# A change to a kernel

A Trainium2 kernel in raw Bass for eight cores. Each change is traced through the code before it is run; then its result is given, and at the end why.

## The inputs

From the reference program:

~~~python
D_MODEL = 1024
BATCH = 4
SEQ = 8192
DEPTH = 1
GLA_HEADS = 4
GLA_DV = D_MODEL // GLA_HEADS
GLA_DK = GLA_DV // 2
GLA_RANK = 16
GLA_TAU = 16.0
GLA_CHUNK = 64
SWA_HD = 64
SWA_HEADS = D_MODEL // SWA_HD
SWA_KV_HEADS = 2
SWA_WINDOW = 128
ROPE_DIM = SWA_HD // 4
ROPE_THETA = 500000.0
D_FF = 2816
CONV_W = 3
N_BRANCH = 2
LN_EPS = 1e-5
RMS_EPS = 1e-6
ALPHA = (2.0 * DEPTH) ** 0.25
BETA = (8.0 * DEPTH) ** -0.25
N_MOD = 6
SPLITS = (
    GLA_HEADS * GLA_DK,
    GLA_HEADS * GLA_DK,
    GLA_HEADS * GLA_DV,
    GLA_HEADS * GLA_DV,
    GLA_RANK,
    SWA_HEADS * SWA_HD,
    SWA_KV_HEADS * SWA_HD,
    SWA_KV_HEADS * SWA_HD,
    N_BRANCH * D_MODEL,
)
D_IN = sum(SPLITS)
SPLIT_POINTS = tuple(int(v) for v in np.cumsum(SPLITS)[:-1])
def setup_inputs(seed: int = 0) -> dict:
    key = jax.random.key(seed)
    ks = jax.random.split(key, 20)
    f32 = jnp.float32
    L, D = DEPTH, D_MODEL
    nrm = lambda k, shape, s: jax.random.normal(k, shape, f32) * s
    return {
        "x": nrm(ks[0], (BATCH, SEQ, D), 1.0),
        "c": nrm(ks[1], (BATCH, D), 1.0),
        "positions": jnp.broadcast_to(jnp.arange(SEQ, dtype=jnp.int32), (BATCH, SEQ)),
        "w_ada": nrm(ks[2], (L, D, N_MOD * D), 0.5 * D ** -0.5),
        "b_ada": nrm(ks[3], (L, N_MOD * D), 0.01),
        "w_in": nrm(ks[4], (L, D, D_IN), D ** -0.5),
        "gla_w_lr": nrm(ks[5], (L, GLA_RANK, GLA_HEADS * GLA_DK), GLA_RANK ** -0.5),
        "gla_b_lr": nrm(ks[6], (L, GLA_HEADS * GLA_DK), 0.01),
        "gla_norm_g": 1.0 + nrm(ks[7], (L, GLA_DV), 0.01),
        "swa_sinks": nrm(ks[8], (L, SWA_HEADS), 1.0),
        "w_o": nrm(ks[9], (L, D, D), BETA * D ** -0.5),
        "ln1_g": 1.0 + nrm(ks[10], (L, D), 0.01),
        "ln1_b": nrm(ks[11], (L, D), 0.01),
        "w_up": nrm(ks[12], (L, D, 2 * D_FF), D ** -0.5),
        "conv_w": nrm(ks[13], (L, CONV_W, 2 * D_FF), CONV_W ** -0.5),
        "conv_b": nrm(ks[14], (L, 2 * D_FF), 0.01),
        "w_down": nrm(ks[15], (L, D_FF, D), BETA * D_FF ** -0.5),
        "ln2_g": 1.0 + nrm(ks[16], (L, D), 0.01),
        "ln2_b": nrm(ks[17], (L, D), 0.01),
    }
~~~

## The kernel

This version passes the check below. Parts that the changes do not touch are left out, as marked.

~~~python
import numpy as np
from contextlib import ExitStack
import concourse.bass as bass
import concourse.mybir as mybir
from concourse.bass_utils import run_bass_kernel_spmd
F32 = mybir.dt.float32
BF16 = mybir.dt.bfloat16
I32 = mybir.dt.int32
AF = mybir.ActivationFunctionType
ALU = mybir.AluOpType
D = 1024
KC = 8
# ... lines 13 to 22 left out
NPRE = 31
NSUB = 33
NTILE = 8
GROUPS = [list(range(i, min(i + 4, NPRE))) for i in range(0, NPRE, 4)]
NG = len(GROUPS)
ROWS = {0: (0, 1, 2, 3), 1: (4, 5, 6, 7), 2: (8, 9, 10), 3: (11,)}
SBUF_BASE = 16512
SBUF_END = 229344
class Sig:
    def __init__(self, nc, st, name):
        self.sem = st.enter_context(nc.semaphore(name))
# ... lines 34 to 39 left out
    def landed(self, *event):
        self.n += 16
        self.value[event] = self.n
        return 16
    def of(self, *event):
        return self.value[event] if self.counted else 1
# ... lines 46 to 51 left out
class Region:
    def __init__(self, nc, start, end):
        self.nc, self.at, self.end = nc, start, end
    def put(self, name, shape, dt=F32):
        size = int(np.prod(shape[1:])) * (2 if dt == BF16 else 4)
        start = self.at
        self.at = (start + size + 31) // 32 * 32
        assert self.at <= self.end, (name, self.at, self.end)
        return self.nc.alloc_sbuf_tensor_at(name, list(shape), dt, offset=start)
# ... lines 61 to 84 left out
POOL_PRE = [("ln0", "b", 0), ("ln", "n", 0), ("ln", "n", 1), ("ln", "n", 2), ("ln", "n", 3), ("casts", "g", 0)]
def mix_steps(step):
    out = []
    for s in range(NSUB):
# ... lines 89 to 101 stand in the diff
POOL_STEP = [("kv", "s", 0), ("ln1", "w", 0), ("ln", "n", 0), ("qb", "s", 1), ("D", "s", 0), ("y", "t", 0), ("ga", "s", 1)]
PE_JOIN = {("v", 0, 0): [("GT", 0, 0)], ("v", 0, 1): [("GT", 0, 1)], ("qb", 0, 0): [("S", 0, 0), ("GT", 0, 2)], ("qb", 0, 1): [("S", 0, 1), ("GT", 0, 3)],
           ("D", 0, 0): [("S", 0, 2)], ("q", 0, 0): [("S", 0, 3)]}
ACT_JOIN = {("z", 0, 0): [("GT", 0, 0)], ("v", 0, 1): [("S", 0, 0)], ("qb", 0, 0): [("GT", 0, 2), ("S", 0, 1)], ("qb", 0, 1): [("S", 0, 2)],
# ... lines 106 to 110 left out
def joined(order, places):
    out = []
    for unit in order:
        out.append(unit)
# ... lines 115 to 124 stand in the diff
            ("sc", LAST, 3), ("o", LAST, 0), ("fst", 0, 1), ("pv", LAST, 0), ("fxT", 0, 1), ("fst", 0, 2), ("pt", LAST, 1), ("fst", 0, 3), ("fxT", 0, 3), ("pv", LAST, 1),
            ("fhalo", 0, 2), ("fedge", 0, 0), ("fup", 0, 0), ("fup", 0, 1), ("fup", 0, 2), ("wo", LAST, 0), ("wo", LAST, 1), ("ln1", LAST, 0), ("fup", 0, 3),
            ("fup", 0, 4)]
POOL_TURN = [("finit", 0, 0), ("fst", -1, 0), ("ln1", PREV, 0), ("fst", 0, 0), ("fst", 0, 1), ("fst", 0, 2), ("fst", 0, 3), ("y", LAST, 0), ("fup", 0, 0),
# ... lines 129 to 153 left out
def build():
# ... lines 155 to 185 left out
    with st:
        def sig(name):
            return Sig(nc, st, name)
# ... lines 189 to 198 left out
        ident_bf = Region(nc, ident_at, SBUF_END).put("ident_bf", [128, 128], BF16)
# ... lines 200 to 212 left out
        modcol = creg.put("modcol", [128, 2, KC])
# ... lines 214 to 217 left out
        kT = creg.put("kT", [128, 2, 128], BF16)
# ... lines 219 to 237 left out
        r2 = Region(nc, p2_at, c_start)
        zt = r2.put("zt", [128, 512])
        qtm_at = r2.at
        qtm = r2.put("qtm", [128, 16, 64], BF16)
        late_at = r2.at
        ln_bc = r2.put("ln_bc", [128, 2, D])
        P = r2.put("P", [128, 16, 128], BF16)
# ... lines 245 to 249 left out
        xn = r2.put("xn", [128, D], BF16)
        hT0 = r2.put("hT0", [128, KC, 128], BF16)
        E1 = r2.put("E1", [128, 512])
        E2 = r2.put("E2", [128, 512])
        hTs = [hT0, r2.put("hT1", [128, KC, 128], BF16)]
        acc_at = r2.at
# ... lines 256 to 263 stand in the diff
        kqT = r2.put("kqT", [128, 8, 128], BF16)
        va = [r2.put("va0", [128, D], BF16), va1]
        qT = r2.put("qT", [128, 8, 128], BF16)
        sq = r2.put("sq", [128, 256], BF16)
        r2.at += 512
        RA = r2.put("RA", [128, D], BF16)
        SB = r2.put("SB", [128, D], BF16)
# ... lines 271 to 274 left out
        tb_at = r2.at
        tb = r2.put("tb", [128, D])
        ktm = r2.put("ktm", [128, 128], BF16)
        ybf = Region(nc, p2_at, early_end).put("ybf", [128, D], BF16)
        yT = Region(nc, qtm_at, early_end).put("yT", [128, KC, 128], BF16)
        gate1 = Region(nc, gate1_at, c_start).put("gate1", [128, D])
        stage = [ya, tb]
        r0 = Region(nc, w_o_at, w_o_at + 16384)
        rowb = [r0.put("rowb%d" % i, [1, 512]) for i in range(2)]
        lraP = r0.put("lraP", [17, 512])
        kTM = r0.put("kTM", [128, 4, 512], BF16)
        r1 = Region(nc, p2_at, early_end)
        pt_ = [r1.put("pt%d" % i, [128, 512]) for i in range(2)]
# ... lines 288 to 293 left out
        hTp = r1.put("hTp", [128, KC, 512], BF16)
        G = r1.put("G", [128, 4, D])
        sc1row = Region(nc, late_at, early_end).put("sc1row", [128, D])
        GT = Region(nc, late_at + 4096, early_end).put("GT", [128, 4, KC, 128], BF16)
# ... lines 298 to 301 left out
        al.at = p2_at + 2048
        posi = al.put("posi", [128, NSUB + 1], I32)
        al.at = p2_at + 4096
# ... lines 305 to 317 left out
        r3.at = early_end
# ... lines 319 to 322 left out
        h2T = r3.put("h2T", [128, KC, 512], BF16)
        assert r3.at == acc_at
        acc = [r3.put("acc%d" % i, [128, 512]) for i in range(5)]
# ... lines 326 to 329 left out
        r3.at = c_start
# ... lines 331 to 349 left out
        PE_MIX, ACT_MIX, DVE_MIX, POOL_MIX = (joined([("xT", 0, 0)] + mix_steps(step), places) for step, places in (
            (PE_STEP, PE_JOIN), (ACT_STEP, ACT_JOIN), (DVE_STEP, DVE_JOIN), (POOL_STEP, POOL_JOIN)))
# ... lines 352 to 359 left out
        for name, i, a in PE_MIX:
            if name == "fup":
                acc_uses += [("up", i, a, 0), ("up", i, a, 1)]
            elif name == "fdown":
                acc_uses += [("down", i, a)]
        aidx = {key: i for i, key in enumerate(acc_uses)}
# ... lines 366 to 371 stand in the diff
        d_x = [sig("d_x%d" % i) for i in range(4)]
        d_xo = [sig("d_xo%d" % i) for i in range(4)]
        d_stage = [sig("d_stage%d" % i) for i in range(2)]
        d_wup = [sig("d_wup%d" % i) for i in range(11)]
        d_wdn = [sig("d_wdn%d" % i) for i in range(3)]
        d_xa = [sig("d_xa%d" % i) for i in range(2)]
# ... lines 378 to 387 stand in the diff
                "cp", "m", "AT", "U", "ein", "qm", "km", "PT", "den", "tb", "tb2", "ya", "RA", "x", "h2T", "halo", "edge", "acc", "dn"))
        g_init, g_rstd, g_wo, g_ktm, g_qtm, g_T, g_RA, g_y, g_aff, g_init3, g_edge, g_f, g_out = (
            sig("g_" + n) for n in ("init", "rstd", "wo", "ktm", "qtm", "T", "RA", "y", "aff", "init3", "edge", "f", "out"))
# ... lines 391 to 405 left out
        def sync_program(sy):
            def const(s, dst, src):
                sy.dma_start(out=dst, in_=src).then_inc(s.sem, s.landed())
            def load_x(m):
                src = x_main[m * 128:(m + 1) * 128, :] if m >= 0 else x_pre[(m + NPRE) * 128:(m + NPRE + 1) * 128, :]
                if m >= 4:
                    sy.wait_ge(d_xo[xslot(m - 4)].sem, d_xo[xslot(m - 4)].of(m - 4))
                elif m - 4 >= -NPRE:
                    sy.wait_ge(a_xn.sem, a_xn.of(m - 4))
                sy.dma_start(out=xr[xslot(m)][:, :], in_=src).then_inc(d_x[xslot(m)].sem, d_x[xslot(m)].landed(m))
            def load_rowb(i):
                v, hh = ADA[i]
                sy.dma_start(out=rowb[i % 2][:, :], in_=b_ada_d[:, v * D + hh * 512:v * D + hh * 512 + 512]).then_inc(
                    d_rowb[i % 2].sem, d_rowb[i % 2].landed(i))
            def row(i):
                v, hh = ADA[i]
                sy.wait_ge(v_row.sem, v_row.of(i))
                sy.dma_start(out=s_rows[v:v + 1, hh * 512:hh * 512 + 512], in_=rowb[i % 2][:, :]).then_inc(
                    d_rowo[i % 2].sem, d_rowo[i % 2].landed(i))
                if i + 2 < 12:
                    sy.wait_ge(d_rowo[i % 2].sem, d_rowo[i % 2].of(i))
# ... lines 427 to 450 left out
            for i in range(2):
                sy.wait_ge(d_rowo[i].sem, d_rowo[i].of(10 + i))
            const(d_sh1, sh1row[:, :], s_rows[0:1, :].partition_broadcast(128))
            sy.wait_ge(v_kout.sem, v_kout.of(NG - 1, 3))
            const(d_sc1, sc1row[:, :], s_rows[1:2, :].partition_broadcast(128))
            sy.wait_ge(p_pre.sem, p_pre.of("GT", 3))
            sy.wait_ge(v_Gb.sem, v_Gb.of(3))
            const(d_gate1, gate1[:, :], s_rows[2:3, :].partition_broadcast(128))
            for kc in range(KC):
                if kc >= 2:
                    sy.wait_ge(g_wo.sem, g_wo.of(kc - 2))
                sy.dma_start(out=stage[kc % 2][:, :], in_=w_o_d[kc * 128:(kc + 1) * 128, :]).then_inc(d_stage[kc % 2].sem, d_stage[kc % 2].landed(kc))
            sy.wait_ge(p_pre.sem, p_pre.of("S", 3))
            for i in range(2):
                sy.dma_start(out=ln_bc[:, i, :], in_=ln_rows_d[i:i + 1, :].partition_broadcast(128)).then_inc(d_lnbc.sem, d_lnbc.landed(i))
            def store_x1(t):
                sy.wait_ge(g_aff.sem, g_aff.of(t))
                sy.dma_start(out=s_x1[t * 128:(t + 1) * 128, :], in_=xr[xslot(t)][:, :]).then_inc(d_xo[xslot(t)].sem, d_xo[xslot(t)].landed(t))
            def load_up(j0, j1):
                for j in range(j0, j1):
                    key = up_key[j]
                    sy.wait_ge(p_mix.sem, p_mix.of(key[0], LAST, key[1]))
                    sy.dma_start(out=w_up[j][:, :, :], in_=s_up.rearrange("(k p) c -> p k c", p=128)[:, :, j * 512:(j + 1) * 512]).then_inc(
                        d_wup[j].sem, d_wup[j].landed())
            def load_down(i):
                k0, k1 = ((0, 8), (8, 16), (16, 22))[i]
                sy.dma_start(out=w_down[:, k0:k1, :], in_=s_down.rearrange("(k p) c -> p k c", p=128)[:, k0:k1, :]).then_inc(d_wdn[i].sem, d_wdn[i].landed())
            def load_xa(i, s):
                k = lidx3[("ln", i, s)]
                if k >= 2:
                    sy.wait_ge(a_xn.sem, a_xn.of(*ln3s[k - 2][1:]))
                r0 = 128 + i * 512 + s * 128 if i >= 0 else 0
                if k < 2:
                    t = (NSUB - 4, NSUB - 3)[k]
                    sy.wait_ge(d_xo[xslot(t)].sem, d_xo[xslot(t)].of(t))
                sy.wait_ge(d_xo[xslot(r0 // 128)].sem, d_xo[xslot(r0 // 128)].of(r0 // 128))
                sy.dma_start(out=xas[k % 2][:, :], in_=s_x1[r0:r0 + 128, :]).then_inc(d_xa[k % 2].sem, d_xa[k % 2].landed(i, s))
            def load_xb(i, s):
                k = 4 * i + s
                if k >= 2:
                    u = k - 2
                    sy.wait_ge(d_out[k % 2].sem, d_out[k % 2].of(u // 4, u % 4))
                else:
                    t = (LAST, PREV)[k]
# ... lines 495 to 506 stand in the diff
            load_xa(0, 0)
            sy.wait_ge(v_ropeq.sem, v_ropeq.of(LAST, 1))
            sy.wait_ge(p_mix.sem, p_mix.of("z", LAST))
            with nc.allow_non_contiguous_dma("1024 values"):
                for v in range(2):
                    sy.dma_start(out=mod3[:, v, :], in_=cols(s_rows[3 + v:4 + v, :])).then_inc(d_mod3.sem, d_mod3.landed(v))
            for n, (dst, src) in enumerate(((cw[:, :, :], cw_col_d.rearrange("p (a b) -> p a b", a=3)), (cb[:, :], cb_col_d[:, :]), (flag3[:, :], flag_d[:, :]))):
                sy.dma_start(out=dst, in_=src).then_inc(d_c3.sem, d_c3.landed(n))
# ... lines 515 to 521 left out
            sy.wait_ge(d_cast_down.sem, d_cast_down.of(10))
            sy.wait_ge(p_mix.sem, p_mix.of("wo", LAST, 1))
# ... lines 524 to 527 left out
            for n, (dst, src) in enumerate(((gate2[:, :], s_rows[5:6, :].partition_broadcast(128)), (ln3[:, 0, :], ln_rows_d[2:3, :].partition_broadcast(128)),
                                            (ln3[:, 1, :], ln_rows_d[3:4, :].partition_broadcast(128)))):
                sy.dma_start(out=dst, in_=src).then_inc(d_late.sem, d_late.landed(n))
# ... lines 531 to 534 left out
            for name, i, a in FFN:
# ... lines 536 to 539 left out
                elif name == "fb":
                    sy.wait_ge(g_out.sem, g_out.of(i, a))
                    k = 4 * i + a
                    sy.dma_start(out=out_d[k * 128:(k + 1) * 128, :], in_=xbs[k % 2][:, :]).then_inc(d_out[k % 2].sem, d_out[k % 2].landed(i, a))
                    if k + 2 < 4 * NTILE:
                        load_xb((k + 2) // 4, (k + 2) % 4)
            for k in (4 * NTILE - 2, 4 * NTILE - 1):
                sy.wait_ge(d_out[k % 2].sem, d_out[k % 2].of(k // 4, k % 4))
        def tensor_program(te):
            rings = {"a": (0, 1, 2, 3), "k": (4, 5, 6, 7), "proj": (1, 2, 3), "up": (0, 1, 2, 3), "down": (4, 5), "xt": (6, 7)}
            turn, freed = {}, {}
            def take(ring, use, s, *event):
                if type(ring) is int:
                    b = ring
                else:
                    i = turn.get(ring, 0)
                    turn[ring] = i + 1
                    b = rings[ring][i % len(rings[ring])]
                if b in freed:
                    s0, event0 = freed[b]
                    te.wait_ge(s0.sem, s0.of(*event0))
                freed[b] = (s, event)
                bank_of[use] = b
                return banks[b]
            def done(m, s, *event):
                m.then_inc(s.sem, s.up(*event))
# ... lines 566 to 571 left out
            def pre_xT(g, i):
                n = len(GROUPS[g])
                bkb = take("a", ("pxT", g, i), a_hTp if i % 2 == 0 else v_hTp, g, i)[:, :].bitcast(BF16)
                if i == 0:
                    te.wait_ge(a_xn.sem, a_xn.of(GROUPS[g][-1] - NPRE))
# ... lines 577 to 581 left out
            def pre_lra(g, a):
# ... lines 583 to 586 left out
                te.wait_ge(a_hTp.sem, a_hTp.of(g, 2))
# ... lines 588 to 591 left out
            def pre_z(g, h):
                W = 128 * len(GROUPS[g])
                bk = take("a", ("pz", g, h), v_ls, g, h)
                if h == 0:
                    te.wait_ge(a_lraP.sem, a_lraP.of(g))
# ... lines 597 to 615 left out
            def pre_G(g, i):
# ... lines 617 to 619 left out
                te.wait_ge(a_kTM.sem, a_kTM.of(g, 1))
# ... lines 621 to 629 left out
            def GT_(g, h):
# ... lines 631 to 635 left out
            def S_(g, h):
# ... lines 637 to 656 left out
            def xT(n, a):
                te.wait_ge(a_xn.sem, a_xn.of(n))
# ... lines 659 to 666 left out
            def proj(use, s, rhs, s0, *event, ring="proj"):
                bk = take(ring, use, s0, *event)
                for kc in range(KC):
                    m = te.matmul(bk[:, 0:rhs.shape[2]], lhsT=hTs[s % 2][:, kc, :], rhs=rhs[:, kc, :], start=(kc == 0), stop=(kc == KC - 1))
                done(m, p_mix, *use)
            def have_w(s, key):
                if s == 0:
# ... lines 674 to 680 stand in the diff
                done(m, p_mix, "lra", s)
            def kv(s, a):
                proj(("kv", s), s, w_sm[:, :, 16:272], v_ropek, s, ring=0)
            def z(s, a):
                bk = take("proj", ("z", s), v_ls, s)
                te.wait_ge(a_lra.sem, a_lra.of(s))
# ... lines 687 to 690 left out
            def qb(s, j):
# ... lines 692 to 701 left out
            def ga(s, j):
                have_w(s, ("ga", j))
                proj(("ga", s, j), s, w512[("ga", j)], a_RA, s, j)
            def gb(s, j):
                have_w(s, ("gb", j))
                proj(("gb", s, j), s, w512[("gb", j)], a_SB, s, j)
            def D_(s, a):
                bk = take("proj", ("D", s), a_E, s)
                te.wait_ge(v_ls.sem, v_ls.of(s))
                done(te.matmul(bk[:, :], lhsT=tri, rhs=zt[:, :], start=True, stop=True), p_mix, "D", s, 0)
                bk = take(0, ("Lc", s), v_ein, s)
# ... lines 713 to 730 stand in the diff
                for i in range(2):
                    bk = take(4 + i, ("U", t, i), v_U, t, 2 * i + 1)
                    for h in (2 * i, 2 * i + 1):
                        m = te.matmul(bk[:, (h % 2) * 256:(h % 2) * 256 + 256], lhsT=km[:, h * 128:(h + 1) * 128],
                                      rhs=va[t % 2][:, h * 256:(h + 1) * 256], start=True, stop=True)
                    done(m, p_mix, "U", t, i)
            def o_(t, a):
                te.wait_ge(v_AT.sem, v_AT.of(t))
                te.wait_ge(g_T.sem, g_T.of(t))
                for i in range(2):
                    bk = take(6 + i, ("o", t, i), v_ya, t, 2 * i + 1)
# ... lines 742 to 753 stand in the diff
                        rows_ = slice(g * 64, g * 64 + 64)
                        m = te.matmul(bks[g][:, i * 256:(i + 1) * 256], lhsT=qT[rows_, 2 * u + i, :], rhs=kT[rows_, :, :].rearrange("p a k -> p (a k)"),
                                      start=True, stop=True)
                done(m, p_mix, "sc", t, u)
            def pt(t, i):
                bkb = take(4, ("pt", t, i), v_PT, t, i)[:, :].bitcast(BF16)
                te.wait_ge(a_P.sem, a_P.of(t, 2 * i + 1))
# ... lines 761 to 763 left out
            def pv(t, i):
# ... lines 765 to 769 left out
                for j in range(8):
                    g, r = j // 4, j % 4
                    at = (g * 3 + r) * 65 if r < 3 else (g * 2 + i) * 65
                    oap = (own if r < 3 else shared)[:, at:at + 65]
                    te.matmul(oap, lhsT=PTc[:, j, :], rhs=vb[:, vslot(t), g, :], start=True, stop=False)
# ... lines 775 to 787 stand in the diff
            def y(t, a):
                bkb = take(4, ("y", t), a_yT, t)[:, :].bitcast(BF16)
                te.wait_ge(g_y.sem, g_y.of(t))
# ... lines 791 to 793 left out
            def wo(t, j):
                bk = take("proj", ("wo", t, j), v_x, t, j)
                te.wait_ge(a_yT.sem, a_yT.of(t))
# ... lines 797 to 808 left out
            def xT3(i, s):
                bkb = take("xt" if i > 0 else "proj", ("xT3", i, s), *((a_h2T, i, s) if s % 2 == 0 else (v_h2T, i, s)))[:, :].bitcast(BF16)
                te.wait_ge(a_xn.sem, a_xn.of(i, s))
# ... lines 812 to 814 left out
            def halo_(i, piece):
                bk = take(0, ("halo",), v_halo) if piece == 0 else banks[bank_of[("halo",)]]
                if piece == 0:
                    te.wait_ge(a_h2T.sem, a_h2T.of(-1, 0))
# ... lines 819 to 825 left out
            def up(i, p):
                if p == 0:
                    te.wait_ge(a_h2T.sem, a_h2T.of(i, 2))
# ... lines 829 to 836 left out
            def down(i, g):
                s, half = g // 2, g % 2
                bk = take("down", ("down", i, g), v_dn, i, g, "psum")
                for kk in range(22):
                    if i == 0 and g == 0 and kk in (0, 8, 16):
                        te.wait_ge(d_wdn[kk // 8].sem, d_wdn[kk // 8].of())
                    if g == 0:
                        te.wait_ge(g_f.sem, g_f.of(i, kk))
# ... lines 845 to 851 stand in the diff
                if name in units:
                    units[name](s, a)
        def scalar_program(ac):
            def full(s, use, *event):
                ac.wait_ge(s.sem, s.of(*event))
                return banks[bank_of[use]]
            def after(s, *event):
                ac.wait_ge(s.sem, s.of(*event))
            def act(out, in_, func, s, *event, **kw):
                ac.activation(out=out, in_=in_, func=func, **kw).then_inc(s.sem, s.up(*event))
# ... lines 862 to 871 left out
            def trig(g, a):
# ... lines 873 to 920 left out
            def GT_(g, h):
                bkb = full(p_pre, ("GT", h), "GT", h)[:, :].bitcast(BF16).rearrange("p (k f) -> p k f", k=KC)
                act(GT[:, h, :, :], bkb, AF.Copy, a_GT, h)
            def S_(g, h):
                bk = full(p_pre, ("S", h), "S", h)
                act(U[:, h, :], bk[:, 0:256], AF.Copy, a_U, h)
            def kv(s, a):
# ... lines 928 to 935 left out
                act(ktm[:, :].rearrange("p (g d) -> p g d", g=2)[:, :, 16:64], bk[:, 0:128].rearrange("p (g d) -> p g d", g=2)[:, :, 16:64],
                    AF.Copy, a_kv, s)
            def ln0(g, a):
                ln(0, 0)
# ... lines 940 to 947 stand in the diff
            def xT(n, a):
# ... lines 949 to 956 stand in the diff
            def lra(s, a):
                bk = full(p_mix, ("lra", s), "lra", s)
                if s:
# ... lines 960 to 970 left out
            def v(s, j):
                bk = full(p_mix, ("v", s, j), "v", s, j)
                if s >= 2 and j == 0:
                    after(p_mix, "o", s - 2, 1)
# ... lines 975 to 985 stand in the diff
                    after(p_mix, "pt", t - 1, 1)
                cs = kslot(t)
                for g in range(2):
                    view = banks[bank_of[("sc", t, u, g)]][:, :].rearrange("p (i s k) -> p i s k", i=2, s=2)
# ... lines 990 to 992 left out
                if u == 3:
                    after(v_m, t, "e")
                    act(esum[:, :], esum[:, :], AF.Exp, a_es, t)
# ... lines 996 to 1002 stand in the diff
            def D_(s, a):
                bk = full(p_mix, ("D", s), "D", s, 0)
                if s:
# ... lines 1006 to 1012 left out
            def o_(t, a):
# ... lines 1014 to 1031 left out
            def ga(s, j):
# ... lines 1033 to 1035 left out
                act(RA[:, j * 512:(j + 1) * 512], bk[:, :], AF.Tanh, a_RA, s, j, scale=0.5)
            def gb(s, j):
                bk = full(p_mix, ("gb", s, j), "gb", s, j)
                if s and j == 0:
# ... lines 1040 to 1056 stand in the diff
                after(g_rstd, ("ln1", t))
                act(xr[xslot(t)][:, :], xr[xslot(t)][:, :], AF.Identity, a_norm, t, scale=rn[:, par, 1:2], bias=rn[:, par, 2:3])
            run_units = {"ln": pre_ln, "trig": trig, "xT": pre_xT, "lra": pre_lra, "z": pre_z, "w": pre_k, "kT": pre_kT, "ln0": ln0}
            for name, g, a in ACT_RUN:
# ... lines 1061 to 1099 left out
            def gelu(i, p):
# ... lines 1101 to 1103 left out
            def up(i, p):
                for e in range(2):
# ... lines 1106 to 1113 left out
                    act(a[:, :], bk[:, :], AF.Identity, a_acc, i, p, e, scale=cw[:, 2, c:c + 1], bias=cb[:, c:c + 1])
                if p:
                    gelu(i, p - 1)
# ... lines 1117 to 1123 stand in the diff
                if name in units:
                    units[name](s, a)
        def vector_program(ve):
            def full(s, use, *event):
                ve.wait_ge(s.sem, s.of(*event))
                return banks[bank_of[use]]
            def after(s, *event):
                ve.wait_ge(s.sem, s.of(*event))
            def done(m, s, *event):
                m.then_inc(s.sem, s.up(*event))
# ... lines 1134 to 1183 left out
                done(ve.tensor_scalar(out=modcol[:, 1, :], in0=modcol[:, 1, :], scalar1=1.0, scalar2=None, op0=ALU.add), v_one, "col")
            def norm(key, x, st_, mv_, index, keys):
# ... lines 1186 to 1258 left out
            def GT_(g, h):
# ... lines 1260 to 1268 left out
            def kv(s, a):
# ... lines 1270 to 1277 left out
                done(rotate(bk[:, 0:128], 2, 0, s, "k"), v_ropek, s)
            def ln0(g, a):
                ln(0, 0)
            def ln(n, a):
# ... lines 1282 to 1292 stand in the diff
                                          scalar2=modcol[:, 0, kc:kc + 1], op0=ALU.mult, op1=ALU.add), v_hT, *((n,) if c == 3 else (n, c)))
            def z(s, a):
                after(a_z, s, "ln")
                bk = banks[bank_of[("z", s)]]
                done(ve.scalar_tensor_tensor(out=zt[:, :], in0=bk[:, :], scalar=0.0, in1=zt[:, :], op0=ALU.min, op1=ALU.subtract), v_ls, s)
            def sc(t, u):
# ... lines 1299 to 1320 left out
            def A_(t, a):
# ... lines 1322 to 1341 left out
            def qb(s, j):
# ... lines 1343 to 1346 left out
            def D_(s, a):
# ... lines 1348 to 1355 left out
                after(v_ein, s, "in")
                done(ve.tensor_copy(out=ll[:, :], in_=l2[:, :, 1]), v_ein, s)
            def q(s, a):
# ... lines 1359 to 1365 stand in the diff
                after(a_E, s)
                if s:
                    after(p_mix, "U", s - 1, 1)
                done(ve.tensor_tensor(out=km[:, :], in0=bk[:, :], in1=E2[:, :], op=ALU.mult), v_km, s)
            def o_(t, a):
# ... lines 1371 to 1410 left out
            def ga(s, j):
# ... lines 1412 to 1415 left out
            def wo(t, j):
# ... lines 1417 to 1419 left out
            def ln1(t, a):
# ... lines 1421 to 1500 left out
            units = {"Gb": Gb_, "GT": GT_, "ln": ln, "xT": xT, "kv": kv, "z": z, "sc": sc, "A": A_, "U": U_, "qb": qb, "D": D_, "q": q, "k": k, "o": o_, "pt": pt, "pv": pv,
# ... lines 1502 to 1506 left out
        def pool_program(po):
            def after(s, *event):
                po.wait_ge(s.sem, s.of(*event))
            def done(m, s, *event):
                m.then_inc(s.sem, s.up(*event))
            def cast(dst, c0, n, s):
                po.dma_start(out=dst[:, :, :], in_=w_in_d.rearrange("(k p) c -> p k c", p=128)[:, :, c0:c0 + n]).then_inc(s.sem, s.landed())
            def slab(i):
                v, hh = ADA[i]
                po.dma_start(out=w512[slab_key[i]][:, :, :], in_=w_ada_d.rearrange("(k p) c -> p k c", p=128)[:, :, v * D + hh * 512:v * D + hh * 512 + 512]
                             ).then_inc(d_w[slab_key[i]].sem, d_w[slab_key[i]].landed("ada", i))
# ... lines 1518 to 1592 left out
                rstd(("ln", n), mv, rn, eps_ln, mhalf, nidx, norms, used(("ln", n)))
            def kv(s, a):
                rope_k(s)
            def qb(s, j):
# ... lines 1597 to 1603 stand in the diff
                    done(po.tensor_tensor(out=qtm[:, :, 8:16], in0=rt1[:, :, 1, :], in1=rt2[:, :, 0, :], op=ALU.add), g_qtm, s)
            def T_(s, a):
                after(a_e, s)
                if s:
# ... lines 1608 to 1617 left out
            def ga(s, j):
# ... lines 1619 to 1628 left out
            def ln1(t, a):
# ... lines 1630 to 1637 left out
            def wo(zero, kc):
# ... lines 1639 to 1680 left out
            units = {"wo": wo, "ln": ln, "kv": kv, "qb": qb, "D": T_, "ga": ga, "y": y, "ln1": ln1,
# ... lines 1682 to 1684 left out
            for name, s, a in POOL_MIX:
                if name in units:
                    units[name](s, a)
                if name == "ln1" and s < len(casts):
                    dst, src, sg = casts[s]
                    po.dma_start(out=dst, in_=src).then_inc(sg.sem, sg.landed(s if s < 8 else s - 8))
# ... lines 1691 to 1713 left out
def host_inputs(x, c, positions, w_ada, b_ada, w_in, gla_w_lr, gla_b_lr, gla_norm_g, swa_sinks,
# ... lines 1715 to 1718 left out
    qa, ka, va, ra, lra, qb, kb, vb, gates = np.split(w_in, sp, axis=1)
    qb = np.concatenate([np.concatenate([qb[:, 64 * h:64 * h + 64], qb[:, 64 * (h + 8):64 * (h + 8) + 64]], axis=1) for h in range(8)], axis=1)
# ... lines 1721 to 1754 left out
def kernel(x, c, positions, w_ada, b_ada, w_in, gla_w_lr, gla_b_lr, gla_norm_g, swa_sinks,
           w_o, ln1_g, ln1_b, w_up, conv_w, conv_b, w_down, ln2_g, ln2_b):
    B, S, _ = x.shape
# ... lines 1758 to 1768 left out
~~~

## The check

Each version is built for the chip and then run in the instruction-level simulator with its race detector on. The run must end, and the outputs must be finite and agree with the reference within bounds. A version can fail by a data race, a semaphore race, a deadlock, NaN or inf, wrong values, a read of memory that it has not written, or a refusal by the build. The simulator fills memory that was never written with NaN and refuses most reads of bytes that still belong to an earlier tile. The race detector takes semaphore waits and drains, with what follows from them, as order. Queue order serves between TensorE's matmuls and transposes, except in the row-tile case below; on another engine it does not order a compute instruction's write after an earlier compute instruction's read, whatever the distance. It also counts as data races, when nothing orders them, two engines on one PSUM bank and 32-partition quadrant, reads included; two matmuls from different row tiles of one tiling mode into one bank and quadrant; and two Pool instructions in which different Q7 cores both read or both write the same 16 partitions, the cores being counted from each operand's start partition. A wait on an engine's compute instruction covers its earlier compute instructions. Most reads of SBUF or PSUM bytes last written under another tensor's name are refused, padding included.

## Change 1, to the kernel above

~~~diff
--- before.py
+++ after.py
@@ -89,13 +89,13 @@
         runs = {"s": s, "t": s - 1, "w": s - 2, "n": s + 1}
         out += [(name, runs[run], a) for name, run, a in step if 0 <= runs[run] < NSUB]
     return out
-PE_STEP = [("kqT", "t", 0), ("lra", "s", 0), ("sc", "t", 0), ("wo", "w", 0), ("kv", "s", 0), ("A", "t", 0), ("wo", "w", 1), ("U", "t", 0), ("sc", "t", 1),
+PE_STEP = [("lra", "s", 0), ("sc", "t", 0), ("wo", "w", 0), ("kv", "s", 0), ("A", "t", 0), ("wo", "w", 1), ("U", "t", 0), ("sc", "t", 1),
            ("v", "s", 0), ("z", "s", 0), ("v", "s", 1), ("sc", "t", 2), ("o", "t", 0), ("qb", "s", 0), ("qb", "s", 1), ("pt", "t", 0), ("D", "s", 0),
            ("sc", "t", 3), ("q", "s", 0), ("k", "s", 0), ("pv", "t", 0), ("r", "s", 0), ("pt", "t", 1), ("r", "s", 1), ("pv", "t", 1), ("swaT", "s", 0),
-           ("ga", "s", 0), ("ga", "s", 1), ("xT", "n", 0), ("gb", "s", 0), ("gb", "s", 1), ("y", "t", 0)]
-ACT_STEP = [("kqT", "t", 0), ("lra", "s", 0), ("sc", "t", 0), ("kv", "s", 0), ("v", "s", 0), ("sc", "t", 1), ("z", "s", 0), ("v", "s", 1), ("ln1", "w", 0),
+           ("ga", "s", 0), ("ga", "s", 1), ("gb", "s", 0), ("gb", "s", 1), ("y", "t", 0)]
+ACT_STEP = [("lra", "s", 0), ("sc", "t", 0), ("kv", "s", 0), ("v", "s", 0), ("sc", "t", 1), ("z", "s", 0), ("v", "s", 1), ("ln1", "w", 0),
             ("sc", "t", 2), ("qb", "s", 0), ("qb", "s", 1), ("o", "t", 0), ("D", "s", 0), ("sc", "t", 3), ("ln", "n", 0), ("r", "s", 0), ("r", "s", 1),
-            ("swaT", "s", 0), ("ga", "s", 0), ("ga", "s", 1), ("xT", "n", 0), ("gb", "s", 0), ("gb", "s", 1), ("y", "t", 0)]
+            ("swaT", "s", 0), ("ga", "s", 0), ("ga", "s", 1), ("gb", "s", 0), ("gb", "s", 1), ("y", "t", 0)]
 DVE_STEP = [("sc", "t", 0), ("wo", "w", 0), ("kv", "s", 0), ("A", "t", 0), ("wo", "w", 1), ("sc", "t", 1), ("U", "t", 0), ("ln1", "w", 0), ("sc", "t", 2),
             ("z", "s", 0), ("ln", "n", 0), ("qb", "s", 0), ("pt", "t", 0), ("qb", "s", 1), ("D", "s", 0), ("sc", "t", 3), ("o", "t", 0), ("q", "s", 0),
             ("k", "s", 0), ("pv", "t", 0), ("pt", "t", 1), ("pv", "t", 1), ("xT", "n", 0), ("ga", "s", 1)]
@@ -115,10 +115,10 @@
         out += places.get(unit, ())
     return out
 LAST, PREV = NSUB - 1, NSUB - 2
-PE_TURN = [("kqT", LAST, 0), ("sc", LAST, 0), ("wo", PREV, 0), ("A", LAST, 0), ("wo", PREV, 1), ("sc", LAST, 1), ("fxT", -1, 0), ("sc", LAST, 2), ("o", LAST, 0), ("fhalo", 0, 0),
+PE_TURN = [("sc", LAST, 0), ("wo", PREV, 0), ("A", LAST, 0), ("wo", PREV, 1), ("sc", LAST, 1), ("fxT", -1, 0), ("sc", LAST, 2), ("o", LAST, 0), ("fhalo", 0, 0),
            ("fxT", 0, 0), ("pt", LAST, 0), ("fhalo", 0, 1), ("sc", LAST, 3), ("fxT", 0, 1), ("pv", LAST, 0), ("fxT", 0, 2), ("fhalo", 0, 2), ("pt", LAST, 1),
            ("fxT", 0, 3), ("pv", LAST, 1), ("fup", 0, 0), ("fup", 0, 1), ("y", LAST, 0), ("fup", 0, 2), ("wo", LAST, 0), ("wo", LAST, 1), ("fup", 0, 3), ("fup", 0, 4)]
-ACT_TURN = [("kqT", LAST, 0), ("sc", LAST, 0), ("fln", -1, 0), ("sc", LAST, 1), ("ln1", PREV, 0), ("fln", 0, 0), ("sc", LAST, 2), ("fxT", -1, 0), ("o", LAST, 0),
+ACT_TURN = [("sc", LAST, 0), ("fln", -1, 0), ("sc", LAST, 1), ("ln1", PREV, 0), ("fln", 0, 0), ("sc", LAST, 2), ("fxT", -1, 0), ("o", LAST, 0),
             ("fxT", 0, 0), ("sc", LAST, 3), ("fln", 0, 1), ("fln", 0, 2), ("fxT", 0, 2), ("fln", 0, 3), ("fup", 0, 0), ("fup", 0, 1), ("y", LAST, 0),
             ("fup", 0, 2), ("fup", 0, 3), ("ln1", LAST, 0), ("fup", 0, 4)]
 DVE_TURN = [("fst", -1, 0), ("sc", LAST, 0), ("wo", PREV, 0), ("A", LAST, 0), ("wo", PREV, 1), ("sc", LAST, 1), ("ln1", PREV, 0), ("fmod", 0, 0), ("fst", 0, 0), ("sc", LAST, 2), ("pt", LAST, 0),
@@ -256,8 +256,8 @@
         va1 = r2.put("va1", [128, D], BF16)
         sil = r2.put("sil", [128, D], BF16)
         U = r2.put("U", [128, 4, 256])
-        qm = r2.put("qm", [128, 512], BF16)
-        km = r2.put("km", [128, 512], BF16)
+        qk = r2.put("qk", [128, 2, 512], BF16)
+        qm, km = qk[:, 0, :], qk[:, 1, :]
         fbuf_at = r2.at
         Tm = r2.put("Tm", [128, 4, 256], BF16)
         AT = r2.put("AT", [128, 4, 128], BF16)
@@ -366,6 +366,7 @@
         d_cst, d_cb, d_flag, d_ccol, d_wlr, d_gn, d_sink, d_pos, d_sc1, d_sh1, d_bcol, d_lnbc, d_gate1, d_wsm, d_c3, d_late, d_mod3, d_cast_up, d_cast_down = (
             sig("d_" + n) for n in ("cst", "cb", "flag", "ccol", "wlr", "gn", "sink", "pos", "sc1", "sh1", "bcol", "lnbc", "gate1", "wsm", "c3", "late", "mod3",
                                     "cast_up", "cast_down"))
+        d_xT, d_kq, d_qT = sig("d_xT"), sig("d_kq"), sig("d_qT")
         d_rowb = [sig("d_rowb%d" % i) for i in range(2)]
         d_rowo = [sig("d_rowo%d" % i) for i in range(2)]
         d_w = {key: sig("d_w_%s%d" % key) for key in w512}
@@ -378,10 +379,10 @@
         d_xb = [sig("d_xb%d" % i) for i in range(2)]
         d_out = [sig("d_out%d" % i) for i in range(2)]
         p_pre, p_mix, p_ffn = sig("p_pre"), sig("p_mix"), sig("p_ffn")
-        a_silc, a_trig, a_xn, a_hTp, a_lraP, a_z, a_w, a_kTM, a_GT, a_U, a_hT, a_lra, a_v, a_kv, a_qtm, a_kqT, a_P, a_es, a_E, a_e, a_sq, \
-            a_rms, a_qT, a_kT, a_sil, a_RA, a_SB, a_yT, a_h2T, a_halo, a_acc, a_gelu, a_norm = (
-            sig("a_" + n) for n in ("silc", "trig", "xn", "hTp", "lraP", "z", "w", "kTM", "GT", "U", "hT", "lra", "v", "kv", "qtm", "kqT", "P",
-                "es", "E", "e", "sq", "rms", "qT", "kT", "sil", "RA", "SB", "yT", "h2T", "halo", "acc", "gelu", "norm"))
+        a_silc, a_trig, a_xn, a_hTp, a_lraP, a_z, a_w, a_kTM, a_GT, a_U, a_hT, a_lra, a_v, a_kv, a_qtm, a_P, a_es, a_E, a_e, a_sq, \
+            a_rms, a_kT, a_sil, a_RA, a_SB, a_yT, a_h2T, a_halo, a_acc, a_gelu, a_norm = (
+            sig("a_" + n) for n in ("silc", "trig", "xn", "hTp", "lraP", "z", "w", "kTM", "GT", "U", "hT", "lra", "v", "kv", "qtm", "P",
+                "es", "E", "e", "sq", "rms", "kT", "sil", "RA", "SB", "yT", "h2T", "halo", "acc", "gelu", "norm"))
         v_c, v_sc, v_ang, v_row, v_one, v_stat, v_hTp, v_ls, v_scan, v_tot, v_kout, v_s0, v_G, v_Gb, v_GT, v_hT, v_ropek, v_ropeq, v_cp, v_m, v_AT, v_U, \
             v_ein, v_qm, v_km, v_PT, v_den, v_tb, v_tb2, v_ya, v_RA, v_x, v_h2T, v_halo, v_edge, v_acc, v_dn = (
             sig("v_" + n) for n in ("c", "sc", "ang", "row", "one", "stat", "hTp", "ls", "scan", "tot", "kout", "s0", "G", "Gb", "GT", "hT", "ropek", "ropeq",
@@ -495,12 +496,35 @@
                     sy.wait_ge(d_xo[xslot(t)].sem, d_xo[xslot(t)].of(t))
                 r0 = 128 + k * 128
                 sy.dma_start(out=xbs[k % 2][:, :], in_=s_x1[r0:r0 + 128, :]).then_inc(d_xb[k % 2].sem, d_xb[k % 2].landed(i, s))
-            for s in range(2, NSUB):
+            def turn_q(s):
+                sy.wait_ge(g_qtm.sem, g_qtm.of(s))
+                sy.wait_ge(a_qtm.sem, a_qtm.of(s, 1))
+                if s:
+                    sy.wait_ge(p_mix.sem, p_mix.of("sc", s - 1, 3))
+                sy.dma_start_transpose(out=qT[:, :, :], in_=qtm[:, :, :].rearrange("p a d -> p (a d)")).then_inc(d_qT.sem, d_qT.landed(s))
+            def turn_x(n):
+                sy.wait_ge(a_xn.sem, a_xn.of(n))
+                if n >= 2:
+                    sy.wait_ge(p_mix.sem, p_mix.of("gb", n - 2, 1))
+                else:
+                    sy.wait_ge(p_pre.sem, p_pre.of("G", NG - 1, 7))
+                sy.dma_start_transpose(out=hTs[n % 2][:, :, :], in_=xn[:, :]).then_inc(d_xT.sem, d_xT.landed(n))
+            def turn_qk(t):
+                sy.wait_ge(v_km.sem, v_km.of(t))
+                if t:
+                    sy.wait_ge(p_mix.sem, p_mix.of("o", t - 1, 1))
+                sy.dma_start_transpose(out=kqT[:, :, :], in_=qk[:, :, :].rearrange("p a b -> p (a b)")).then_inc(d_kq.sem, d_kq.landed(t))
+            for s in range(NSUB):
                 if s == LAST:
                     sy.wait_ge(d_cast_up.sem, d_cast_up.of(7))
                     load_up(0, 3)
-                store_x1(s - 2)
-                if s + 2 < NSUB:
+                if s >= 2:
+                    store_x1(s - 2)
+                turn_q(s)
+                if s + 1 < NSUB:
+                    turn_x(s + 1)
+                turn_qk(s)
+                if s >= 2 and s + 2 < NSUB:
                     load_x(s + 2)
             load_up(3, 5)
             load_xa(-1, 0)
@@ -674,7 +698,8 @@
                     te.wait_ge(d_w[key].sem, d_w[key].of())
             def lra(s, a):
                 bk = take(0, ("lra", s), a_lra, s)
-                te.wait_ge(a_hT.sem, a_hT.of(s))
+                if s == 0:
+                    te.wait_ge(a_hT.sem, a_hT.of(s))
                 te.wait_ge(v_hT.sem, v_hT.of(s))
                 for kc in range(KC):
                     m = te.matmul(bk[0:16, 0:128], lhsT=w_sm[:, kc, 0:16], rhs=hTs[s % 2][:, kc, :], start=(kc == 0), stop=(kc == KC - 1))
@@ -713,18 +738,11 @@
                 for h in range(4):
                     m = te.matmul(bk[:, 2 * h:2 * h + 2], lhsT=zt[:, h * 128:(h + 1) * 128], rhs=selc, start=True, stop=True)
                 done(m, p_mix, "D", s, 1)
-            def kqT_(t, a):
-                bkb = take(6, ("kqT", t), a_kqT, t)[:, :].bitcast(BF16)
-                te.wait_ge(v_km.sem, v_km.of(t))
-                for i in range(8):
-                    src = (km if i < 4 else qm)[:, (i % 4) * 128:(i % 4 + 1) * 128]
-                    m = te.transpose(bkb[:, i * 128:(i + 1) * 128], src, ident_bf[:, :])
-                done(m, p_mix, "kqT", t)
             def A_(t, a):
                 bk = take(7, ("A", t), v_AT, t)
-                te.wait_ge(a_kqT.sem, a_kqT.of(t))
+                te.wait_ge(d_kq.sem, d_kq.of(t))
                 for h in range(4):
-                    m = te.matmul(bk[:, h * 128:(h + 1) * 128], lhsT=kqT[:, h, :], rhs=kqT[:, 4 + h, :], start=True, stop=True)
+                    m = te.matmul(bk[:, h * 128:(h + 1) * 128], lhsT=kqT[:, 4 + h, :], rhs=kqT[:, h, :], start=True, stop=True)
                 done(m, p_mix, "A", t)
             def U_(t, a):
                 te.wait_ge(a_v.sem, a_v.of(t, 1))
@@ -742,12 +760,12 @@
                     for h in (2 * i, 2 * i + 1):
                         oap = bk[:, (h % 2) * 256:(h % 2) * 256 + 256]
                         te.matmul(oap, lhsT=AT[:, h, :], rhs=va[t % 2][:, h * 256:(h + 1) * 256], start=True, stop=False)
-                        m = te.matmul(oap, lhsT=kqT[:, 4 + h, :], rhs=Tm[:, h, :], start=False, stop=True)
+                        m = te.matmul(oap, lhsT=kqT[:, h, :], rhs=Tm[:, h, :], start=False, stop=True)
                     done(m, p_mix, "o", t, i)
             def sc(t, u):
                 bks = [take((6 if u == 1 else 4) + g, ("sc", t, u, g), a_P, t, u) for g in range(2)]
                 if u == 0:
-                    te.wait_ge(a_qT.sem, a_qT.of(t))
+                    te.wait_ge(d_qT.sem, d_qT.of(t))
                     te.wait_ge(a_kT.sem, a_kT.of(t))
                 for i in range(2):
                     for g in range(2):
@@ -775,13 +793,6 @@
                     m = te.matmul(oap, lhsT=PTp[:, j, :], rhs=vb[:, vslot(t - 1), g, :], start=False, stop=True)
                 done(m, p_mix, "pv", t, i)
             def swaT(s, a):
-                if s >= 0:
-                    bkb = take(6, ("qT", s), a_qT, s)[:, :].bitcast(BF16)
-                    te.wait_ge(g_qtm.sem, g_qtm.of(s))
-                    te.wait_ge(a_qtm.sem, a_qtm.of(s, 1))
-                    for c in range(8):
-                        m = te.transpose(bkb[:, c * 128:(c + 1) * 128], qtm[:, 2 * c:2 * c + 2, :].rearrange("p a d -> p (a d)"), ident_bf[:, :])
-                    done(m, p_mix, "qT", s)
                 bkb = take(0, ("kT", s), a_kT, s)[:, :].bitcast(BF16)
                 te.wait_ge(g_ktm.sem, g_ktm.of(s))
                 done(te.transpose(bkb[:, 0:128], ktm[:, :], ident_bf[:, :]), p_mix, "kT", s)
@@ -845,7 +856,7 @@
                     m = te.matmul(bk[:, :], lhsT=fbuf[:, kk, s * 128:(s + 1) * 128], rhs=w_down[:, kk, half * 512:(half + 1) * 512],
                                   start=(kk == 0), stop=(kk == 21))
                 done(m, p_ffn, "down", i, g)
-            units = {"GT": GT_, "S": S_, "xT": xT, "lra": lra, "kv": kv, "z": z, "v": v, "qb": qb, "q": q, "k": k, "r": r, "ga": ga, "gb": gb, "D": D_, "kqT": kqT_, "A": A_,
+            units = {"GT": GT_, "S": S_, "xT": xT, "lra": lra, "kv": kv, "z": z, "v": v, "qb": qb, "q": q, "k": k, "r": r, "ga": ga, "gb": gb, "D": D_, "A": A_,
                      "U": U_, "o": o_, "sc": sc, "pt": pt, "pv": pv, "swaT": swaT, "y": y, "wo": wo,
                      "fxT": xT3, "fhalo": halo_, "fup": up, "fdown": down}
             for name, s, a in PE_MIX[1:]:
@@ -940,8 +951,10 @@
             def ln(n, a):
                 par = nidx[("ln", n)] % 8
                 after(g_rstd, ("ln", n))
-                if n:
-                    after(p_mix, "xT", n - 1, 1)
+                if n > 1:
+                    after(d_xT, n - 1)
+                elif n:
+                    after(p_mix, "xT", 0, 1)
                 else:
                     after(p_pre, "G", NG - 2, 7)
                 act(xn[:, :], xr[xslot(n)][:, :], AF.Identity, a_xn, n, scale=rn[:, par, 1:2], bias=rn[:, par, 2:3])
@@ -949,8 +962,6 @@
                 bkb = full(p_mix, ("xT", n, 0), "xT", n, 0)[:, :].bitcast(BF16)
                 if n == 0:
                     after(v_one, "col")
-                if n >= 2:
-                    after(p_mix, "gb", n - 2, 1)
                 for kc in range(4):
                     act(hTs[n % 2][:, kc, :], bkb[:, kc * 128:(kc + 1) * 128], AF.Identity, a_hT, *((n,) if kc == 3 else (n, kc)),
                         scale=modcol[:, 1, kc:kc + 1], bias=modcol[:, 0, kc:kc + 1])
@@ -975,11 +986,6 @@
                 elif s == 0 and j == 0:
                     after(p_pre, "GT", 0)
                 act(va[s % 2][:, j * 512:(j + 1) * 512], bk[:, :], AF.Copy, a_v, s, j)
-            def kqT_(t, a):
-                bkb = full(p_mix, ("kqT", t), "kqT", t)[:, :].bitcast(BF16).rearrange("p (i t) -> p i t", i=8)
-                if t:
-                    after(p_mix, "o", t - 1, 1)
-                act(kqT[:, :, :], bkb, AF.Copy, a_kqT, t)
             def sc(t, u):
                 after(v_m, t, u)
                 if t and u == 0:
@@ -996,7 +1002,7 @@
             def qb(s, j):
                 bk = full(p_mix, ("qb", s, j), "qb", s, j)
                 if s and j == 0:
-                    after(p_mix, "qT", s - 1)
+                    after(d_qT, s - 1)
                 if s >= 2 and j == 0:
                     after(p_mix, "wo", s - 2, 1)
                 act(qtm[:, 8 * j:8 * j + 8, 16:64], bk[:, :].rearrange("p (h d) -> p h d", d=64)[:, :, 16:64], AF.Copy, a_qtm, s, j)
@@ -1040,17 +1046,14 @@
                     after(v_tb2, s - 1)
                 act(SB[:, j * 512:(j + 1) * 512], bk[:, :], AF.Tanh, a_SB, s, j, scale=0.5)
             def swaT(s, a):
-                if s >= 0:
-                    bkb = full(p_mix, ("qT", s), "qT", s)[:, :].bitcast(BF16).rearrange("p (c t) -> p c t", c=8)
-                    if s:
-                        after(p_mix, "sc", s - 1, 3)
-                    act(qT[:, :, :], bkb, AF.Copy, a_qT, s)
                 bkb = full(p_mix, ("kT", s), "kT", s)[:, :].bitcast(BF16)
                 if s >= 1:
                     after(p_mix, "sc", s - 1, 3)
                 act(kT[:, kslot(s), :], bkb[:, 0:128], AF.Copy, a_kT, s)
             def y(t, a):
                 bkb = full(p_mix, ("y", t), "y", t)[:, :].bitcast(BF16).rearrange("p (k t) -> p k t", k=KC)
+                if t + 1 < NSUB:
+                    after(d_qT, t + 1)
                 act(yT[:, :, :], bkb, AF.Copy, a_yT, t)
             def ln1(t, a):
                 par = nidx[("ln1", t)] % 8
@@ -1117,7 +1120,7 @@
             def out(i, s):
                 x = xbs[(4 * i + s) % 2]
                 norm3(("out", i, s), x[:, :], x[:, :], a_norm, i, s)
-            units = {"GT": GT_, "S": S_, "ln": ln, "xT": xT, "lra": lra, "kv": kv, "z": z, "v": v, "kqT": kqT_, "sc": sc, "qb": qb, "D": D_, "o": o_, "r": r, "ga": ga, "gb": gb,
+            units = {"GT": GT_, "S": S_, "ln": ln, "xT": xT, "lra": lra, "kv": kv, "z": z, "v": v, "sc": sc, "qb": qb, "D": D_, "o": o_, "r": r, "ga": ga, "gb": gb,
                      "swaT": swaT, "y": y, "ln1": ln1,
                      "fln": ln3_, "fxT": xT3, "fup": up, "flast": gelu, "fnorm": out}
             for name, s, a in ACT_MIX:
@@ -1282,11 +1285,14 @@
                 after(d_x[xslot(n)], n)
                 norm(("ln", n), xr[xslot(n)], stats, mv, nidx, norms)
             def xT(n, a):
+                if n:
+                    after(d_xT, n)
+                    for kc in range(KC):
+                        done(ve.tensor_scalar(out=hTs[n % 2][:, kc, :], in0=hTs[n % 2][:, kc, :], scalar1=modcol[:, 1, kc:kc + 1],
+                                              scalar2=modcol[:, 0, kc:kc + 1], op0=ALU.mult, op1=ALU.add), v_hT, *((n,) if kc == KC - 1 else (n, kc)))
+                    return
                 bkb = full(p_mix, ("xT", n, 1), "xT", n, 1)[:, :].bitcast(BF16)
-                if n >= 2:
-                    after(p_mix, "gb", n - 2, 1)
-                if n == 0:
-                    after(v_one, "col")
+                after(v_one, "col")
                 for c in range(4):
                     kc = 4 + c
                     done(ve.tensor_scalar(out=hTs[n % 2][:, kc, :], in0=bkb[:, c * 128:(c + 1) * 128], scalar1=modcol[:, 1, kc:kc + 1],
@@ -1359,7 +1365,7 @@
                 bk = full(p_mix, ("q", s, 0), "q", s, 0)
                 after(a_E, s, 1)
                 if s:
-                    after(p_mix, "kqT", s - 1)
+                    after(d_kq, s - 1)
                 done(ve.scalar_tensor_tensor(out=qm[:, :], in0=bk[:, :], scalar=float(QSCALE), in1=E1[:, :], op0=ALU.mult, op1=ALU.mult), v_qm, s)
             def k(s, a):
                 bk = full(p_mix, ("k", s, 0), "k", s, 0)
@@ -1597,7 +1603,7 @@
                 if j == 1:
                     after(v_ropeq, s, 1)
                     if s:
-                        after(p_mix, "qT", s - 1)
+                        after(d_qT, s - 1)
                     if s >= 2:
                         after(p_mix, "wo", s - 2, 1)
                     po.tensor_tensor(out=qtm[:, :, 0:8], in0=rt1[:, :, 0, :], in1=rt2[:, :, 1, :], op=ALU.subtract)
~~~

### Trace

1. Hunks in diff order.
- Step lists lose `kqT` (PE, ACT) and `xT` "n" (PE, ACT); DVE keeps `xT`. The TURN lists lose `kqT`.
- `qm`, `km` become halves of `qk` [128,2,512] bf16.
- Semaphores `d_xT`, `d_kq`, `d_qT` are added; `a_kqT`, `a_qT` go.
- SP gains `turn_q`, `turn_x`, `turn_qk`; its loop starts at s=0.
- PE: `lra` waits `a_hT` only at s=0; `kqT_` and the qT half of `swaT` go (bank 6); `A_`, `o_` swap kqT halves; `sc` waits `d_qT`.
- ACT: `ln`, `xT`, `qb`, `swaT`, `y` change waits.
- DVE: `xT` scales hTs in place; `q` waits `d_kq`.
- Pool `qb` waits `d_qT`.

2. Space and halves. Two [128,512] bf16 tiles took 1024 B each; `qk` takes 2048 B, so `fbuf_at` is unmoved. The flat row is q in columns 0-511, k in 512-1023, so blocks 0-3 of kqT are q heads and 4-7 are k heads. `lhsT=kqT[:, 4 + h, :], rhs=kqT[:, h, :]` is k against q, as before; `o_` uses `kqT[:, h, :]`, q. The swap is consistent.

3. Is the transpose legal? All three are bf16, 128 partitions in, SBUF out, issued from SP. Tile starts are rounded to 32 B by `Region.put`. The Trainium skill's DMA page asks for HWDGE, an SBUF destination, a 2-byte dtype, partitions in multiples of 16 and 32-byte alignment; each is met. Each takes [128,1024] to [128,8,128], block c holding columns 128c..128c+127 turned; the qtm view, two 64-wide heads per block, matches the old `qtm[:, 2*c:2*c+2]`. The skill does not spell out the block order of a three-dimensional output, a residual risk. The same page warns of two transposing streams; all of these are issued from SP, hence one stream.

4. hTs. `turn_x(1)` writes hT1 after `a_xn(1)` and `p_pre G(NG-1,7)`. Could hT1's bytes still be live in the pre-phase? SP has already passed `p_pre.of("GT", 3)`, `v_Gb.of(3)` and `p_pre.of("S", 3)` before the loop, so readers of G and GT are finished; hT1's own bytes lie in `hp[1]`, whose last reader is the `G(NG-1,7)` that `turn_x(1)` waits for. `turn_x(2)` waits `gb(0,1)`, PE's last use of hT0; a middle one, `turn_x(17)`, waits `gb(15,1)`; the last, `turn_x(32)`, waits `gb(30,1)`. DVE waits `d_xT(n)` and scales eight blocks, each out equal to its in0, with no partial overlap. kc=7 records `(n,)`, on which `lra` waits. The affine is applied to the same bf16 transposed values as before.
modcol: the n=0 call on DVE waits `v_one "col"` before any n≥1 call.

5. xn. ACT `ln(1)` waits `p_mix xT(0,1)`, since n=0 still goes through PE; `ln(2)` waits `d_xT(1)`, and so on to `ln(32)`, `d_xT(31)`. In the turn, `fln` (0, 0) rewrites xn's bytes. Is `d_xT(32)` known there? Its own waits are left out, but ACT has waited for `lra(32)`, PE `lra(32)` waited `v_hT(32)`, and DVE waited `d_xT(32)`. The chain holds.

6. kqT and qk. `turn_qk(t)` waits `v_km(t)`; DVE runs q before k, so qm is covered too. It waits `o(t-1,1)`, after A, so the old kqT is finished with. Overwriting qm: `after(d_kq, s - 1)`. Overwriting km in `k(s)`: `U(s-1,1)` and `a_E` are named, `d_kq` is not. But `q(s)` precedes `k(s)` on DVE and has waited `d_kq(s-1)`, which closes it.

7. qtm, qT, yT. ACT qb (j=0) and Pool qb wait `d_qT(s-1)`. `turn_q(s)` waits both writers, and `sc(s-1,3)` for qT's readers. yT lies on `qtm_at`, both 2048 B: ACT `y(t)` runs in step t+1, when qtm holds t+1, and now waits `d_qT(t+1)`. For y(32) the read of qtm(32) was already waited for in y(31). The next qtm write waits `wo(s-2,1)`, yT's reader.

8. Semaphore sharing. The DMA page warns about two DMAs in flight on one semaphore. `turn_x(n+1)` needs `a_xn(n+1)`, whose writer waited `d_xT(n)`. `turn_q(s)` needs ACT and Pool qb, which waited `d_qT(s-1)`. `turn_qk(t)` needs `v_km(t)`, after DVE's `d_kq(t-1)`. One is in flight each time. Three names are added and two removed, leaving the count of semaphores near what it was.

9. Deadlock, middle s=16. SP: store_x1(14) needs wo(14) of step 16; turn_q(16) needs qb(16) and sc(15,3), both in step 16; turn_x(17) needs ln(17), for which load_x(17) went out in iteration 15; turn_qk(16) needs k(16). The first consumers are DVE xT(17) and ACT y(15) at the end of step 16, and A(16) in step 17. No producer stands behind its own consumer. At s=32, `load_up(0,3)` waits for PE units of step 32, none of which needs `d_qT(32)` before ACT's y(31) and sc(32).
First trip: SP must finish the `w_o` loads (`g_wo(5)`) before turn_q(0), and DVE xT(1) now depends on that. Pool's placement of `wo` is left out. stage is ya and tb, working buffers of the mix, which suggests the units sit early, but the lines are not printed. PE's `S 3` follows `q(0)` and needs nothing from the loop.

10. Lost knowledge and banks. Pool's `qb` no longer names PE swaT(s-1), but `v_ropeq(s,1)` follows PE `qb(s,1)`, which is later. PE lost `a_kqT` and `a_qT`; `a_kT(t)` is a later ACT event than the old qT copy. Bank 6 now passes from pv (`v_tb`) to sc u=1 through `take`; every bank wait is recomputed, and any shift of the proj ring keeps consumers in order. Left-out lines might still name `p_mix "kqT"` or a JOIN key `xT`; nothing printed does.

11. Forecast. No fault follows from the printed lines. The riskiest new access is the yT write over qtm while the DMA reads it, closed by `after(d_qT, t + 1)`; next the km overwrite, closed by q's `after(d_kq, s - 1)`. Remaining doubt lies in the hidden Pool `wo` placement (a deadlock if late) and the transpose's block order. A pass is expected.

Verdict before the run: it passes the check (chance of passing: 80 in 100).

### Result

The version passed the check. It also gave the right result on a Trainium2 chip.

## Why change 1 passed

A near version read memory that it had not written, or went out of bounds:

~~~text
RuntimeError: Attempt to read data for sbuf tensor qk_125 (id: 88) accessed memory that's potentially conflicting with
  - qm_107 (line 60, 
~~~

From that version to this one:

~~~diff
--- before.py
+++ after.py
@@ -257,7 +257,6 @@
         sil = r2.put("sil", [128, D], BF16)
         U = r2.put("U", [128, 4, 256])
-        qm_at = r2.at
-        qm = r2.put("qm", [128, 512], BF16)
-        km = r2.put("km", [128, 512], BF16)
+        qk = r2.put("qk", [128, 2, 512], BF16)
+        qm, km = qk[:, 0, :], qk[:, 1, :]
         fbuf_at = r2.at
         Tm = r2.put("Tm", [128, 4, 256], BF16)
@@ -281,5 +280,4 @@
         gate1 = Region(nc, gate1_at, c_start).put("gate1", [128, D])
         stage = [ya, tb]
-        qk = Region(nc, qm_at, fbuf_at).put("qk", [128, 1024], BF16)
         r0 = Region(nc, w_o_at, w_o_at + 16384)
         rowb = [r0.put("rowb%d" % i, [1, 512]) for i in range(2)]
@@ -516,5 +514,5 @@
                 if t:
                     sy.wait_ge(p_mix.sem, p_mix.of("o", t - 1, 1))
-                sy.dma_start_transpose(out=kqT[:, :, :], in_=qk[:, :]).then_inc(d_kq.sem, d_kq.landed(t))
+                sy.dma_start_transpose(out=kqT[:, :, :], in_=qk[:, :, :].rearrange("p a b -> p (a b)")).then_inc(d_kq.sem, d_kq.landed(t))
             for s in range(NSUB):
                 if s == LAST:
~~~

The riskiest place is the new transpose, which reads q and k as one 1024-column row although DVE writes them separately. Two lines make that sound: `qk = r2.put("qk", [128, 2, 512], BF16)` and `qm, km = qk[:, 0, :], qk[:, 1, :]`. DVE's writes to `qm` and `km` therefore land under the name `qk`, and `turn_qk` reads that name after `v_km.of(t)`.

The near version kept `qm` and `km` as tensors and laid `qk = Region(nc, qm_at, fbuf_at).put("qk", [128, 1024], BF16)` over the same 2048 bytes. Its message names a read of `qk_125` conflicting with `qm_107`. The deciding rule is the check's own: most reads of SBUF or PSUM bytes last written under another tensor's name are refused. Addresses and waits were not the complaint. Whether the near version is right on a chip is not run.

The remaining order comes from waits: `after(d_kq, s - 1)` in `q` guards both halves, since `k` follows on DVE; `after(d_qT, t + 1)` in `y` guards qtm's bytes from yT; `sy.wait_ge(p_mix.sem, p_mix.of("o", t - 1, 1))` guards kqT. Every DMA transpose printed is issued from SP, so the DMA page's hazard of two transposing streams does not arise among them.

The trace in hindsight. The forecast was right. Step 6 decided the ordering: `q(s)` waits `d_kq(s-1)` before `k(s)` overwrites km. Step 2 recorded the halves but checked only size and head order; no step asked under which name the DMA reads bytes written as qm and km, which is the fault of the near version.



The pass settles two doubts: the three-dimensional block order in step 3 and, for this build, the deadlock through Pool's unseen `wo` units in step 9. Step 9 guessed that placement from `stage`, and its words on `load_up(0,3)` rest on the unprinted `up_key`. Step 5's turn and step 10's possible leftover names also rested on left-out lines.

To carry over. When one DMA is made to read several buffers as a single row, check that the writers use views of the tensor it reads; such a DMA's read through a second tensor laid over bytes last written under the first one's name is refused by this checker even when addresses and waits are right.
